# A change to a kernel

A Trainium2 kernel in raw Bass. Each change is traced through the code before it is run; then its result is given, and at the end why.

## The inputs

From the reference program:

~~~python
D_MODEL = 1024
BATCH = 1
SEQ = 1024
DEPTH = 1
DEC_BATCH = 1
DEC_SEQ = 32
PAST_LEN = 256
CHUNK = 64
MEM_LEN = 256
HG_HEADS = 4
HG_DIM = 128
HG_WIDTH = HG_HEADS * HG_DIM
FX_HEADS = 8
FX_DIM = 64
FX_WIDTH = FX_HEADS * FX_DIM
MIX_WIDTH = HG_WIDTH + FX_WIDTH
IN_COLS = 4 * HG_WIDTH + 3 * FX_WIDTH + FX_HEADS
Q_BLOCK = 128
XA_HEADS = 4
XA_DIM = D_MODEL // XA_HEADS
N_GROUPS = 4
EXPERTS_PER_GROUP = 8
N_EXPERTS = N_GROUPS * EXPERTS_PER_GROUP
TOP_K = 2
D_EXPERT = 512
ROW_BLOCK = 128
LN_EPS = 1e-5
RMS_EPS = 1e-6
DN_ALPHA = (2 * DEPTH) ** 0.25
DN_BETA = (8 * DEPTH) ** -0.25
kernel_name = 'hymba_style_hgrn2_fox_hmoe_stream_step'
F32 = jnp.float32
~~~

The reference program's inputs, by name, type and shape:

~~~text
x_prompt: float32 [1, 1024, 1024]
x_sample: float32 [1, 32, 1024]
cache_fox_k: float32 [1, 1, 256, 8, 64]
cache_fox_v: float32 [1, 1, 256, 8, 64]
cache_fox_logf: float32 [1, 1, 256, 8]
state_hgrn: float32 [1, 1, 4, 128, 128]
cache_mem_k: float32 [1, 1, 256, 4, 256]
cache_mem_v: float32 [1, 1, 256, 4, 256]
mem_prompt: float32 [1, 256, 1024]
w_in: float32 [1, 1024, 3592]
fox_fbias: float32 [1, 8]
hgrn_lb: float32 [2, 512]
hgrn_norm_g: float32 [1, 512]
w_out: float32 [1, 1024, 1024]
ln1_g: float32 [1, 1024]
ln1_b: float32 [1, 1024]
xa_wq: float32 [1, 1024, 1024]
xa_wk: float32 [1, 1024, 1024]
xa_wv: float32 [1, 1024, 1024]
xa_wo: float32 [1, 1024, 1024]
ln2_g: float32 [1, 1024]
ln2_b: float32 [1, 1024]
moe_w_group: float32 [1, 1024, 4]
moe_b_group: float32 [1, 4]
moe_w_expert: float32 [1, 1024, 32]
moe_b_expert: float32 [1, 32]
moe_w_gate: float32 [1, 32, 1024, 512]
moe_w_up: float32 [1, 32, 1024, 512]
moe_w_down: float32 [1, 32, 512, 1024]
ln3_g: float32 [1, 1024]
ln3_b: float32 [1, 1024]
~~~

## The kernel

This version passes the check below. Parts that the changes do not touch are left out, as marked.

~~~python
import numpy as np
import concourse.bass as bass
from concourse import mybir
from contextlib import ExitStack
F32 = mybir.dt.float32
I32 = mybir.dt.int32
U32 = mybir.dt.uint32
ALU = mybir.AluOpType
ACT = mybir.ActivationFunctionType
AX = mybir.AxisListType
P = 128
D = 1024
KD = D // P
SEQ, DEC = 1024, 32
T = SEQ + DEC
NT = (T + P - 1) // P
PAST, MEM = 256, 256
HH, HD = 4, 128
FH, FD = 8, 64
XH, XD = 4, 256
G, EG = 4, 8
NE = G * EG
DE = 512
KE = DE // P
C = 96
NS = C // 32
NOVER = (2 * T) // C
NB = NE + NOVER
ALPHA = 2.0 ** 0.25
LN_EPS, RMS_EPS = 1e-5, 1e-6
BANK = 512
BIG = 1.0e30
FAR = 65536.0
KX = FD + 2
ROUND = 1.5 * 2.0 ** 23
CLAMP = 80.0
THIRD = T // 3
TQ = T // 4
C_HG, C_FX = HH * HD, FH * FD
def rows_of(t):
    return P if t < NT - 1 else DEC
def cols_of(t):
    return slice(t * P, t * P + rows_of(t))
def build(nc, io):
    ctx = ExitStack()
    with ctx:
        def sem(name):
            return ctx.enter_context(nc.semaphore(name))
        NCONST = 2000
        consts = ctx.enter_context(nc.sbuf_tensor("consts", [P, NCONST], F32))
        cpos = [0]
        def const(n):
            a = cpos[0]
            cpos[0] += n
            assert cpos[0] <= NCONST, cpos[0]
            return consts[:, a:a + n]
# ... lines 57 to 60 left out
        before = const(P)
# ... lines 62 to 92 left out
        gate2 = const(2 * NS).rearrange("p (b a) -> p b a", a=NS)
# ... lines 94 to 96 left out
        ARENA = 51200
        arena = ctx.enter_context(nc.sbuf_tensor("arena", [P, ARENA], F32))
        XT, W, MIX = 0, KD * T, KD * T + 8192
        R = MIX + KD * T
        def at(a, n):
            assert a + n <= ARENA, (a, n)
            return arena[:, a:a + n]
        def view(_at, names, **n):
            size = 1
            for v in n.values():
                size *= v
            return at(_at, size).rearrange(f"p ({names}) -> p {names}", **n)
# ... lines 109 to 141 left out
        Q_IN, K_IN, Q_ALL, MIDDLE, K_END = range(5)
# ... lines 143 to 158 left out
        EXP = [0, 12288, 24576]
        gu = [view(a, "m k n", m=2, k=KD, n=DE) for a in EXP]
        wd = [view(a + 8192, "k n", k=KE, n=D) for a in EXP]
        xe = view(R + 11776, "a s n", a=2, s=NS, n=256)
        xeT = view(R + 13312, "a s k t", a=3, s=NS, k=KD, t=32)
        hh = view(R + 15616, "s n", s=NS, n=P)
        hhT = view(R + 16000, "a s k t", a=3, s=NS, k=KE, t=32)
        ye = [view(R + 17152 + 768 * a, "s n", s=NS, n=256) for a in range(3)]
        sg = view(R + 19456, "s n", s=NS, n=P)
        ln3_par = view(R + 23552, "i n", i=2, n=D)
        Y_TURNS = [(NE + 2 - i) // 3 for i in range(3)]
        rt = [R + 23552]
        def route(names, **n):
            size = 1
            for v in n.values():
                size *= v
            rt[0] += size
            return view(rt[0] - size, names, **n)
# ... lines 177 to 182 left out
        earlier = route("t n", t=NT + 1, n=NE)
        y_row = route("n a", n=NE, a=NS)
        rt[0] = R + 21504
        gl = route("t n", t=NT, n=G)
        gsel = route("t n", t=NT, n=G)
        big = [route("t n", t=NT, n=NE) for _ in range(4)]
        products = view(rt[0] - 3 * NT * NE, "k n", k=2 * NT, n=NE)
        chosen = route("k t n", k=2, t=NT, n=NE)
        first, second = chosen[:, 0], chosen[:, 1]
        vals = route("i t", i=18, t=NT)
        assert rt[0] <= R + 23552
        rt[0] = R + 19968
        overs = route("i e", i=4, e=NE)
        over3 = route("j e", j=NOVER, e=NE)
        gates = route("n a", n=NB, a=NS)
        tokq = route("n a", n=NB, a=NS)
        none_q = route("n a", n=NB, a=NS)
        assert rt[0] <= R + 21504
        rt[0] = R + 13312
        pick = route("k t r", k=2, t=NT, r=C)
        place = route("k t n", k=2, t=NT, n=2 * NB)
        assert rt[0] <= R + 17408
        g1 = view(0, "t n", t=NT, n=D)
        g2 = view(NT * D, "t n", t=NT, n=D)
        scrap = at(R + 9216, D)
        TAIL = [NT - 1] + list(range(NT - 1))
        psum = ctx.enter_context(nc.psum_tensor("psum", [P, 8 * BANK], F32))
        x2_dram = nc.dram_tensor("x2_rows", [T, D], F32, kind="Internal").ap()
        y_dram = nc.dram_tensor("y_blocks", [NB * C, D], F32, kind="Internal").ap()
# ... lines 212 to 247 left out
        places_ready, row_ready = sem("places_ready"), sem("row_ready")
# ... lines 249 to 254 left out
        g_exp, xt_ready, h_ready, y_ready = (sem(n) for n in ("g_exp", "xt_ready", "h_ready", "y_ready"))
        gate_ready = sem("gate_ready")
        o_w, o_down, o_x = ([sem(f"{n}{i}") for i in range(2)] for n in ("o_w", "o_down", "o_x"))
        o_xt, o_gu, o_h, o_dn, o_y = (sem(n) for n in ("o_xt", "o_gu", "o_h", "o_dn", "o_y"))
        places_stored = sem("places_stored")
        o_gate, o_out = sem("o_gate"), sem("o_out")
# ... lines 261 to 263 left out
        def banked(ps):
            return ps.rearrange("p (b n) -> p b n", n=BANK)[:, :, 0:THIRD]
        def thirds(x):
            return x.rearrange("p (b n) -> p b n", n=THIRD)
        jobs, bank_last, taken = {}, {}, {"act": 0, "dve": 0, "gate": 0, "exp": 0}
        def free_banks(pe, key, banks, consumer):
            need = {}
            for b in banks:
                if b in bank_last:
                    _, _, c, n = jobs[bank_last[b]]
                    need[c] = max(need.get(c, 0), n + 1)
            for c, n in need.items():
                pe.wait_ge(evac[c], n)
            if consumer is not None:
                enter_job(key, banks, consumer)
            return psum[:, banks[0] * BANK:(banks[-1] + 1) * BANK]
        def enter_job(key, banks, consumer):
            assert key not in jobs
            jobs[key] = (len(jobs) + 1, banks, consumer, taken[consumer])
            taken[consumer] += 1
            for b in banks:
                bank_last[b] = key
        def filled(eng, key):
            n, banks, _, _ = jobs[key]
            eng.wait_ge(pe_done, n)
            return psum[:, banks[0] * BANK:(banks[-1] + 1) * BANK]
        def wait_count(eng, s, n):
            if not (isinstance(n, int) and n == 0):
                eng.wait_ge(s, n)
        def emptied(eng, key):
            _, _, c, n = jobs[key]
            eng.wait_ge(evac[c], n + 1)
        used = {"act": 0, "dve": 0, "gate": 0, "exp": 0}
        def take(ins, key):
            _, _, c, n = jobs[key]
            assert used[c] == n, (key, used[c], n)
            used[c] += 1
            ins.then_inc(evac[c], 1)
        def chain_of(eng, s):
            n = [0]
            def link(ins):
                n[0] += 1
                ins.then_inc(s, 1)
                eng.wait_ge(s, n[0])
            return link
# ... lines 309 to 311 left out
        def halves(w):
            v = w.rearrange("(k p) n -> p k n", p=P)
            return v[:, 0:4, :], v[:, 4:8, :]
        def colhalf(w, s):
            return w.rearrange("(p k) n -> p k n", k=KD)[:, :, s * 512:(s + 1) * 512]
        W_ORDER = ["fk", "fq", "fv", "zi", "zf", "zq", "zg", "wo1", "wo0", "wk0", "wk1", "wv0", "wv1",
                   "wq0", "wq1", "xo1", "xo0"]
        W_LAST = {"fk": ("FK", NT - 1), "fq": ("FQ", 3), "fv": ("FV", NT - 2), "zf": ("ZF", 3, 2), "zq": ("ZQ", 3, 2),
# ... lines 320 to 322 left out
        def slot_of(name):
            return W_ORDER.index(name) % 2
        def weights(eng, name):
            n = W_ORDER.index(name)
            eng.wait_ge(w_loaded[n % 2], 16 * (n // 2 + 1))
            return wslot[n % 2]
        assert slot_of("wo0") == 0 and slot_of("xo0") == 0
        FOX = [([0, 1, NT - 1, 2, 3], 3, [[0], [1], [2]], 2),
               ([4, 5, 6, 7], 2, [[0, 1], [2, 3]], 2)]
        FOX_FIRST = [0, 5 * FH]
        FV_LATE = [1, NT - 1, 2, 3, 4, 5, 6, 7]
        FV_STEPS = [(0, s) for s in list(range(3 * FH)) + list(range(5 * FH - 4, 5 * FH)) + [5 * FH + 1, 5 * FH + 3]] \
            + [(1, 0), (1, 1)]
        assert FV_LATE[-1] == NT - 2 and len(FV_STEPS) == 4 * len(FV_LATE)
        def key_blocks(i, h):
            if i < NT - 1:
                return [(ka[0:KX, h, j * P:(j + 1) * P], fv[:, j, h * FD:(h + 1) * FD], P) for j in range(i + 1)]
            return [(kac[0:KX, h, j * P:(j + 1) * P], fvc[:, j, h * FD:(h + 1) * FD], P) for j in range(2)] + \
                [(ka[0:KX, h, SEQ:T], fv[0:DEC, NT - 1, h * FD:(h + 1) * FD], DEC)]
        def score_cols(i):
            return (i + 1) * P if i < NT - 1 else PAST + DEC
        HG = [(h, c) for h in range(HH) for c in range(NT)]
        HALVES = [(name, m, c, half) for name, m in
                  [(n, m) for m in range(HH) for n in ("ZF", "ZQ")] + [("ZG", m) for m in range(HH)]
                  for c in range(3) for half in range(2)]
        PER_HEAD = 12
        def hg_step(u):
            steps = [s for s in range(len(HG) + 2) if PER_HEAD + 5 + 4 * s // 3 == u]
            return steps[0] if steps else None
        def hg_head(u, r):
            h = (u - r) // PER_HEAD
            return h if (u - r) % PER_HEAD == 0 and 0 <= h < HH else None
        def third(c):
            return slice(c * THIRD, (c + 1) * THIRD)
        PAIR = [psum[:, 2 * i * BANK:2 * i * BANK + D] for i in range(4)]
        block = ctx.enter_context(nc.Block())
        @block.tensor
        def _(pe):
            mm = nc.tensor.matmul
            def turn(out, a):
                n = a.shape[0]
                return nc.tensor.transpose(out, a, ident[0:n, 0:n])
            def columns(key, banks, consumer, lhs, rhs):
                ps = free_banks(pe, key, banks, consumer)
                for k in range(KD):
                    for c in range(3):
                        last = mm(ps[:, c * BANK:c * BANK + THIRD], lhs(k), rhs[:, k, c * THIRD:(c + 1) * THIRD],
                                  start=(k == 0), stop=(k == KD - 1))
                last.then_inc(pe_done, 1)
            def rows(key, banks, consumer, lhs, rhs, n, width=512):
                ps = free_banks(pe, key, banks, consumer)
                q = width // 4
# ... lines 375 to 385 left out
            def turn_keys(key, banks, src, n, j):
                ps = free_banks(pe, key, banks, "act")
                for h in range(4):
                    last = turn(ps[0:FD, h * P:h * P + n], src[0:n, (4 * j + h) * FD:(4 * j + h + 1) * FD])
                last.then_inc(pe_done, 1)
# ... lines 391 to 531 left out
            def hg_state(h, c):
                return states[:, h % 2, {0: None, NT - 1: 9}.get(c, c), :] if c else None
            def hg_pe(s):
# ... lines 535 to 559 left out
                if 0 <= s - 2 < len(HG):
                    h, c = HG[s - 2]
                    n = rows_of(c)
                    A = hA[h % 2]
# ... lines 564 to 575 left out
            def next_bank():
                ring[0] += 1
                return ring[0] % 4
# ... lines 579 to 598 left out
            def turn_rows(key, banks, consumer, src, n, strided=True):
                ps = free_banks(pe, key, banks, consumer)
                for k in range(KD):
                    a = src[0:n, k:D:KD] if strided else src[0:n, k * P:(k + 1) * P]
                    last = turn(ps[:, k * P:k * P + n], a)
                last.then_inc(pe_done, 1)
# ... lines 605 to 741 left out
            B_U = [psum[:, a * BANK:(a + 2) * BANK] for a in (0, 2, 4)]
            B_Y = psum[:, 6 * BANK:8 * BANK]
            def gate_up(b, by_tile=False):
                for a in range(NS):
                    if by_tile and a < NS - 1:
                        pe.wait_ge(x0_ready, a + 1)
                    if by_tile and a == NS - 1:
                        pe.wait_ge(xt_ready, 1)
                    for k in range(KD):
                        for j in range(4):
                            out = B_U[b][32 * j:32 * j + 32, a * 256:(a + 1) * 256].rearrange("p (m n) -> p m n", m=2)
                            last = mm(out, xeT[:, b, a, k, :], gu[b][:, :, k, j * P:(j + 1) * P],
                                      start=(k == 0), stop=(k == KD - 1))
                return last
            def down(b):
                for a in range(NS):
                    for k in range(KE):
                        for j in range(4):
                            last = mm(B_Y[32 * j:32 * j + 32, a * 256:(a + 1) * 256], hhT[:, b, a, k, :],
                                      wd[b][:, k, j * 256:(j + 1) * 256], start=(k == 0), stop=(k == KE - 1))
                return last
            def step(e, r, turn_n, first=False):
                s, before_s = r % 3, (r - 1) % 3
                if not first:
                    pe.wait_ge(xt_ready, e + 1)
                pe.wait_ge(wg_in[s], 16 * (turn_n + r // 3) + 16)
                pe.wait_ge(wu_in[s], 16 * (turn_n + r // 3) + 16)
                gate_up(s, first).then_inc(gu_done, 1)
                if not first:
                    pe.wait_ge(h_ready, e)
                    pe.wait_ge(wd_in[before_s], 16 * (turn_n + (r - 1) // 3) + 16)
                    if not isinstance(e, int) or e > 1:
                        pe.wait_ge(y_ready, e - 1)
# ... lines 775 to 784 left out
            pe.wait_ge(tables_ready, 1)
            n_over = pe.value_load(over_i[0:1, NOVER:NOVER + 1], min_val=0, max_val=NOVER)
            O_Y = psum[:, 6 * BANK:8 * BANK]
            def spilled(j, b, turn_n):
                pe.wait_ge(o_xt, j + 1)
                pe.wait_ge(o_w[b], 32 * turn_n + 32)
                if isinstance(j, int):
                    pe.wait_ge(y_ready, NE - 1 + j)
                for a in range(NS):
                    for k in range(KD):
                        for q in range(4):
                            out = psum[32 * q:32 * q + 32, (3 * b + a) * BANK:(3 * b + a) * BANK + 256]
                            last = mm(out.rearrange("p (m n) -> p m n", m=2), xeT[:, b, a, k, :],
                                      gu[b][:, :, k, q * P:(q + 1) * P], start=(k == 0), stop=(k == KD - 1))
                    last.then_inc(o_gu, 1)
                pe.wait_ge(o_down[b], 16 * turn_n + 16)
                if isinstance(j, int) and j == 0:
                    pe.wait_ge(y_ready, NE)
                else:
                    pe.wait_ge(o_y, j)
                for a in range(NS):
                    pe.wait_ge(o_h, 3 * j + a + 1)
                    for k in range(KE):
                        for q in range(4):
                            last = mm(O_Y[32 * q:32 * q + 32, a * 256:(a + 1) * 256], hhT[:, b, a, k, :],
                                      wd[b][:, k, q * 256:(q + 1) * 256], start=(k == 0), stop=(k == KE - 1))
                    if a > 0:
                        last.then_inc(o_dn, 1)
            with pe.If(n_over > 0):
                spilled(0, 0, 0)
            with pe.If(n_over > 1):
                spilled(1, 1, 0)
            with pe.If(n_over > 2):
                with pe.Fori(1, NOVER // 2) as i:
                    for b in range(2):
                        with pe.If(2 * i + b < n_over):
# ... lines 821 to 832 left out
        def _(sp):
# ... lines 834 to 856 left out
            def store(dst, src, s=None):
                outs[0] += 16
                sp.dma_start(dst, src).then_inc(out_done, 16)
# ... lines 860 to 893 left out
            def state_load(h):
                sp.dma_start(states[:, h % 2, 9, :], state_src[h]).then_inc(state_in[h % 2], 16)
            def states_out(h):
                emptied(sp, ("DS", h * NT + NT - 1))
                sp.dma_start(io["state_p"][h], states[:, h % 2, 8, :]).then_inc(state_out[h % 2], 16)
                sp.dma_start(io["state_s"][h], states[:, h % 2, 0, :]).then_inc(state_out[h % 2], 16)
# ... lines 900 to 918 left out
            def rows_in(t):
                return io["x_prompt"][0, t * P:(t + 1) * P, :] if t < NT - 1 else io["x_sample"][0]
# ... lines 921 to 944 left out
            def x2_out(t):
                sp.wait_ge(ln_ready, NT + t + 1)
                sp.dma_start(x2_dram[t * P:t * P + rows_of(t), :], x2[0:rows_of(t), t, :]).then_inc(x2_stored, 16)
# ... lines 948 to 967 left out
            def dyn(w, e):
                return w[bass.ds(e, 1)].rearrange("a p k n -> (a p) k n")
            def load_gate_up(e, s):
                sp.wait_ge(gu_done, e - 2)
                sp.dma_start(gu[s][:, 0], dyn(gate_w, e)).then_inc(wg_in[s], 16)
                sp.dma_start(gu[s][:, 1], dyn(up_w, e)).then_inc(wu_in[s], 16)
            def load_down(e, s):
                sp.wait_ge(y_done, e - 2)
                sp.dma_start(wd[s], dyn(down_w, e)).then_inc(wd_in[s], 16)
# ... lines 977 to 984 left out
            sp.wait_ge(tables_ready, 1)
            n_over = sp.value_load(over_i[0:1, NOVER:NOVER + 1], min_val=0, max_val=NOVER)
            def spilled(j, b):
                e = sp.value_load(over_i[0:1, bass.ds(j, 1)], min_val=0, max_val=NE - 1)
                if isinstance(j, int):
                    sp.wait_ge(gu_done, NE - 1 + j)
                else:
                    sp.wait_ge(o_gu, 3 * j - 3)
                sp.dma_start(gu[b][:, 0], dyn(gate_w, e)).then_inc(o_w[b], 16)
                sp.dma_start(gu[b][:, 1], dyn(up_w, e)).then_inc(o_w[b], 16)
                if isinstance(j, int):
                    sp.wait_ge(y_done, NE - 1 + j)
                else:
                    sp.wait_ge(o_dn, 2 * j - 2)
                sp.dma_start(wd[b], dyn(down_w, e)).then_inc(o_down[b], 16)
            with sp.If(n_over > 0):
# ... lines 1001 to 1025 left out
        def _(act):
            A = nc.scalar.activation
            link = chain_of(act, act_chain)
            def copy_job(key, out, src):
                take(A(out, src, ACT.Copy), key)
            def turned_keys(key, dst, col, n, j):
                ps = filled(act, key).rearrange("p (h t) -> p h t", t=P)
                copy_job(key, dst[0:FD, 4 * j:4 * j + 4, col:col + n], ps[0:FD, :, 0:n])
# ... lines 1034 to 1090 left out
            def head_exp(h, piece):
# ... lines 1092 to 1102 left out
                elif piece == 3:
                    act.wait_ge(arg_in_ready, h + 1)
                    if h >= 2:
                        act.wait_ge(ro_ready, h - 1)
                    A(H[:, K_IN, :], H[:, Q_IN, :], ACT.Exp, scale=-1.0).then_inc(exp_done, 1)
                else:
                    A(H[:, Q_IN, :], H[:, Q_IN, :], ACT.Exp).then_inc(exp_done, 1)
            def hg_act(s):
                if s < len(HG):
                    n = rows_of(HG[s][1])
                    copy_job(("KE", s), keT[0:n, s % 3, :], filled(act, ("KE", s))[0:n, 0:P])
                if 0 <= s - 2 < len(HG):
                    h, c = HG[s - 2]
                    n = rows_of(c)
                    copy_job(("HO", s - 2), hq[:, h, c * P:c * P + n], filled(act, ("HO", s - 2))[:, 0:n])
                    if c == NT - 1:
                        act.wait_ge(evac["act"], jobs[("HO", s - 2)][3] + 1)
                        A(hA[h % 2][:, K_IN, :], hq[:, h, :], ACT.Square).then_inc(sq_ready, 1)
            act.wait_ge(fv_out, 32)
            for u, (name, m, c, half) in enumerate(HALVES):
                if half == 1:
# ... lines 1124 to 1130 left out
                    else:
                        if m:
                            act.wait_ge(gated, 3 * (m - 1) + c + 1)
                        A(tmp[:, third(c)], ps, ACT.Exp, scale=-1.0).then_inc(g_exped, 1)
                if hg_step(u) is not None:
                    hg_act(hg_step(u))
# ... lines 1137 to 1148 left out
                if h is not None:
# ... lines 1150 to 1153 left out
                    emptied(act, ("SS", h, 2))
                    A(root, root, ACT.Exp, scale=-0.5).then_inc(rms_ready, 1)
            def ln_scale(u, n):
                act.wait_ge(var_ready, u + 1)
                link(A(lnv[0:n, u % 2:u % 2 + 1], meanvar[0:n, u % 2, 1:2], ACT.Ln, bias=eps_ln[0:n, :]))
                A(rstd[0:n, u % 2:u % 2 + 1], lnv[0:n, u % 2:u % 2 + 1], ACT.Exp, scale=-0.5).then_inc(rstd_ready, 1)
            for i in range(2):
                act.wait_ge(state_out[i], 32 * HH // 2)
# ... lines 1162 to 1203 left out
            act.wait_ge(route_sum, 1)
            A(gl, gl, ACT.Exp).then_inc(route_exped, 1)
            A(vals[:, 4, :], vals[:, 4, :], ACT.Exp).then_inc(route_exped, 1)
            B_Y = psum[:, 6 * BANK:8 * BANK]
            gate_rows = [psum[:, a * BANK:a * BANK + NS * 256].rearrange("p (s m n) -> p s m n", m=2, n=P)[:, :, 0, :]
                         for a in (0, 2, 4)]
            def store_y(rows, slot, s):
                for q in range(4):
                    act.dma_start(rows[:, 256 * q:256 * q + 256].rearrange("(a t) n -> t a n", t=32),
                                  ye[slot][32 * q:32 * q + 32]).then_inc(s, 16)
            def y_rows(e, b, slot, turn_n):
                act.wait_ge(y_done, e + 1)
                act.wait_ge(gate_ready, e + 1)
                wait_count(act, y_out[slot], 16 * NS * turn_n)
                for a in range(NS):
                    last = A(ye[slot][:, a, :], B_Y[:, a * 256:(a + 1) * 256], ACT.Copy, scale=gate2[:, b, a:a + 1])
                last.then_inc(y_ready, 1)
            def act_step(e, r, turn_n):
                act.wait_ge(gu_done, e + 1)
                if not isinstance(e, int) or e > 0:
                    act.wait_ge(h_ready, e)
                A(sg, gate_rows[r % 3], ACT.Exp, scale=-1.0).then_inc(g_exp, 1)
                if not isinstance(e, int) or e > 0:
                    y_rows(e - 1, (r - 1) % 2, (r - 1) % 3, turn_n + (r - 1) // 3)
# ... lines 1228 to 1234 left out
            act.wait_ge(tables_ready, 1)
            n_over = act.value_load(over_i[0:1, NOVER:NOVER + 1], min_val=0, max_val=NOVER)
            O_Y = psum[:, 6 * BANK:8 * BANK]
            def spilled(j, b):
                if isinstance(j, int) and j == 0:
                    act.wait_ge(h_ready, NE)
                else:
                    act.wait_ge(o_h, 3 * j)
                for a in range(NS):
                    act.wait_ge(o_gu, 3 * j + a + 1)
                    A(sg[:, a, :], psum[:, (3 * b + a) * BANK:(3 * b + a) * BANK + P], ACT.Exp, scale=-1.0)\
                        .then_inc(g_exp, 1)
                act.wait_ge(o_gate, j + 1)
                act.wait_ge(o_dn, 2 * j + 1)
                if isinstance(j, int):
                    act.wait_ge(y_out[b], 16 * NS * Y_TURNS[b])
                for a in range(2):
                    A(ye[b][:, a, :], O_Y[:, a * 256:(a + 1) * 256], ACT.Copy, scale=gate2[:, b, a:a + 1])
                act.wait_ge(o_dn, 2 * j + 2)
                A(ye[b][:, 2, :], O_Y[:, 512:768], ACT.Copy, scale=gate2[:, b, 2:3]).then_inc(o_y, 1)
                act.wait_ge(o_y, j + 1)
                store_y(y_dram[bass.ds(j * C + NE * C, C), :], b, o_out)
                act.wait_ge(o_out, 64 * j + 64)
                A(lnv[:, 0:1], eps_ln, ACT.Copy)
            with act.If(n_over > 0):
                spilled(0, 0)
            with act.If(n_over > 1):
                spilled(1, 1)
            with act.If(n_over > 2):
                with act.Fori(1, NOVER // 2) as i:
                    for b in range(2):
                        with act.If(2 * i + b < n_over):
                            spilled(2 * i + b, b)
            for i in range(3):
                act.wait_ge(y_out[i], 16 * NS * Y_TURNS[i])
            A(rstd[:, 1:2], eps_ln, ACT.Copy).then_inc(fin_ready, 1)
            for u, t in enumerate(TAIL):
                n = rows_of(t)
# ... lines 1273 to 1275 left out
                link(A(scrap[0:n, :], y, ACT.Copy, accum_out=total))
                A(neg_mean, total, ACT.Copy, scale=-1.0 / D).then_inc(mean_ready, 1)
                act.wait_ge(mean_ready, u + 1)
                link(A(scrap[0:n, :], y, ACT.Square, bias=neg_mean, accum_out=squares))
                link(A(log_var, squares, ACT.Ln, bias=eps_ln[0:n, :], scale=1.0 / D))
                A(scale, log_var, ACT.Exp, scale=-0.5).then_inc(rstd_ready, 1)
        @block.vector
        def _(dve):
            V = nc.vector
            link = chain_of(dve, dve_chain)
            TS, TT, STT = V.tensor_scalar, V.tensor_tensor, V.scalar_tensor_tensor
            def copy_job(key, out, src):
                take(V.tensor_copy(out, src), key)
            def copy_rows(key, out, n):
                ps = filled(dve, key)
                if n == DEC:
                    for j in range(4):
                        last = V.tensor_copy(out[:, j * P:(j + 1) * P], ps[DEC * j:DEC * j + DEC, 0:P])
                    take(last, key)
                else:
                    copy_job(key, out, ps[0:n, :])
# ... lines 1297 to 1314 left out
            dve.wait_ge(evac["dve"], jobs[("FF",)][3] + 1)
            STT(ffe[0:FH, :], ffz[0:FH, :], -1.0, ffz[0:FH, :], ALU.mult, ALU.min).then_inc(ff_nabs, 1)
            dve.wait_ge(ff_logged, 1)
            STT(fflf[0:FH, :], ffz[0:FH, :], 0.0, ffe[0:FH, :], ALU.min, ALU.subtract).then_inc(logf_ready, 1)
            dve.wait_ge(logf_ready, 1)
            dve.wait_ge(cache_loaded, 16 * 3)
# ... lines 1321 to 1323 left out
            def running(out, src, start):
                keep = one_col[0:FH, :].to_broadcast([FH, src.shape[1]])
                return V.tensor_tensor_scan(out, keep, src, start, ALU.mult, ALU.add)
# ... lines 1327 to 1329 left out
            link(TS(dc[0:FH, :], dc[0:FH, :], -1.0, None, ALU.mult))
            TS(ffe[0:FH, :], ffz[0:FH, :], -1.0, None, ALU.mult).then_inc(decay_ready, 1)
            copy_job(("FV", 0), fv[:, 0, :], filled(dve, ("FV", 0)))
            lf_ps = filled(dve, ("LF",))
# ... lines 1334 to 1382 left out
            def forget_third(h, c):
                f = hk[:, h % 2, third(c)]
                emptied(dve, ("ZF", h, c))
                link(TS(f, f, 1.0, None, ALU.add))
                link(V.reciprocal(f, f))
                last = TS(f, f, lb1[:, h:h + 1], lb[:, h:h + 1], ALU.mult, ALU.add)
                if c == 2:
                    last.then_inc(f_ready, 1)
            def keys_and_sums(h):
                k = hk[:, h % 2, :]
                dve.wait_ge(f_logged, h + 1)
                TS(k, k, -1.0, 1.0, ALU.mult, ALU.add).then_inc(k_ready, 1)
                for c in range(NT):
                    b = hb[:, h % 2, cols_of(c)]
                    last = V.tensor_tensor_scan(b, one_col.to_broadcast([P, rows_of(c)]), b, 0.0, ALU.mult, ALU.add)
                last.then_inc(b_ready, 1)
            def middle_arg(h):
                dve.wait_ge(b_ready, h + 1)
                if h >= 2:
                    dve.wait_ge(pe_done, jobs[("HO", (h - 2) * NT + NT - 1)][0])
                b = hb[:, h % 2, 0:SEQ].rearrange("p (c l) -> p c l", l=P)
                o = hA[h % 2][:, MIDDLE, 0:SEQ].rearrange("p (c l) -> p c l", l=P)
                mid = b[:, :, 63:64].to_broadcast([P, 8, 64])
                TT(o[:, :, 0:64], mid, b[:, :, 0:64], ALU.subtract)
                TT(o[:, :, 64:P], b[:, :, 64:P], mid, ALU.subtract).then_inc(arg_mid_ready, 1)
            def clamp_arg(h):
                dve.wait_ge(arg_in_taken, h + 1)
                a = hA[h % 2][:, Q_IN, :]
                TS(a, a, CLAMP, -CLAMP, ALU.min, ALU.max).then_inc(arg_in_ready, 1)
            def query(h, piece):
                H = hA[h % 2]
                emptied(dve, ("ZQ", h, 2))
                dve.wait_ge(exp_done, 5 * h + (1, 2, 5)[piece])
                if piece == 0:
                    o = H[:, MIDDLE, 0:SEQ].rearrange("p (c l) -> p c l", l=P)[:, :, 64:P]
                    q = hq[:, h, 0:SEQ].rearrange("p (c l) -> p c l", l=P)[:, :, 64:P]
                    TT(o, o, q, ALU.mult)
                elif piece == 1:
                    TT(H[:, Q_ALL, :], H[:, Q_ALL, :], hq[:, h, :], ALU.mult)
                else:
                    TT(H[:, Q_IN, :], H[:, Q_IN, :], hq[:, h, :], ALU.mult).then_inc(hA_dve, 1)
            def read_out(h):
                dve.wait_ge(rms_ready, h + 1)
                TT(hq[:, h, :], hq[:, h, :], hA[h % 2][:, K_IN, :], ALU.mult).then_inc(ro_ready, 1)
                dve.wait_ge(ro_ready, h + 1)
            def gate_third(m, c):
                g = tmp[:, third(c)]
                dve.wait_ge(g_exped, 3 * m + c + 1)
                link(TS(g, g, 1.0, None, ALU.add))
                link(V.reciprocal(g, g))
                ps = filled(dve, ("ZG", m, c))[:, 0:THIRD]
                take(STT(g, ps, gain[:, m:m + 1], g, ALU.mult, ALU.mult), ("ZG", m, c))
                emptied(dve, ("ZG", m, c))
            def gate_head(m, c):
                last = TT(mixT[:, m, third(c)], mixT[:, m, third(c)], tmp[:, third(c)], ALU.mult)
                last.then_inc(gated, 1)
            def hg_dve(s):
# ... lines 1440 to 1448 left out
                if 0 <= s - 1 < len(HG):
                    h, c = HG[s - 1]
                    ps = filled(dve, ("DS", s - 1))
                    S = states[:, h % 2]
# ... lines 1453 to 1499 left out
            def norm(u, t, g, b):
                n = rows_of(t)
                y = x1[0:n, t, :]
                V.bn_stats(stats[0:n, u % 2, 0:6], y[:, 0:512])
                link(V.bn_stats(stats[0:n, u % 2, 6:12], y[:, 512:D]))
                V.bn_aggr(meanvar[0:n, u % 2, :], stats[0:n, u % 2, :]).then_inc(var_ready, 1)
                dve.wait_ge(var_ready, u + 1)
                STT(y, y, meanvar[0:n, u % 2, 0:1], g[0:n, :], ALU.subtract, ALU.mult).then_inc(normed, 1)
                dve.wait_ge(normed, u + 1)
                dve.wait_ge(rstd_ready, u + 1)
                STT(y, y, rstd[0:n, u % 2:u % 2 + 1], b[0:n, :], ALU.mult, ALU.add).then_inc(ln_ready, 1)
            dve.wait_ge(lnp_loaded, 64)
            for t in range(NT):
# ... lines 1513 to 1527 left out
                def up(x, n):
                    return x[:, t].unsqueeze(2).to_broadcast([P, nt, n])
                def along(x, n):
                    return x.unsqueeze(1).to_broadcast([P, nt, n])
# ... lines 1532 to 1567 left out
            for s in range(NT + 4):
                if s < NT:
                    n = rows_of(s)
                    ps = filled(dve, ("XS", s)).rearrange("p (h m) -> p h m", m=MEM)
                    link(V.tensor_reduce(xmx[0:n, s % 2, :], ps[0:n, :, :], AX.X, ALU.max, negate=True))
                    TS(xmx[0:n, s % 2, :], xmx[0:n, s % 2, :], XD ** -0.5, None, ALU.mult).then_inc(xmax_ready, 1)
                    emptied(dve, ("XS", s))
                    link(V.reciprocal(xrv[0:n, s % 2, :], xsm[0:n, s % 2, :]))
# ... lines 1576 to 1610 left out
            RR, OO, EE, TA, TB_ = (vals[:, i:i + 2, :].rearrange("p k t -> p (k t)") for i in (5, 7, 9, 13, 15))
            kt = chosen.rearrange("p k t n -> p (k t) n")
            def of_chosen(src, dst):
                link(TT(products, kt, src.unsqueeze(1).to_broadcast([P, 2 * NT, NE]), ALU.mult))
                link(V.tensor_reduce(dst, products, AX.X, ALU.add))
            of_chosen(e_iota, EE)
            rk = filled(dve, ("RK",))
            V.tensor_copy(overs[:, 0, :], rk[:, NT * NE:(NT + 1) * NE])
            copy_job(("RK",), v, rk[:, 0:NT * NE].rearrange("p (t n) -> p t n", n=NE))
            dve.wait_ge(evac["dve"], jobs[("RK",)][3] + 1)
            cnt, ovn, oend, ost = (overs[:, i, :] for i in range(4))
            link(TS(ovn, cnt, 1.0 / C, -(C / 2 + 0.5) / C, ALU.mult, ALU.add))
            link(TS(ovn, ovn, ROUND, -ROUND, ALU.add, ALU.add))
            link(TS(ovn, ovn, 0.0, None, ALU.max))
            link(V.tensor_tensor_scan(oend, one_col.to_broadcast([P, NE]), ovn, 0.0, ALU.mult, ALU.add))
            link(TT(ost, oend, ovn, ALU.subtract))
            link(TT(products.rearrange("p (k t) n -> p k t n", k=2), chosen, v.unsqueeze(1).to_broadcast([P, 2, NT, NE]), ALU.mult))
            link(V.tensor_reduce(RR, products, AX.X, ALU.add))
            of_chosen(ost, OO)
            link(TS(TB_, RR, 1.0 / C, -(C / 2 - 0.5) / C, ALU.mult, ALU.add))
            link(TS(TB_, TB_, ROUND, -ROUND, ALU.add, ALU.add))
            STT(RR, TB_, -float(C), RR, ALU.mult, ALU.add).then_inc(places_ready, 1)
            link(TS(TA, TB_, 1.0, None, ALU.is_ge))
            link(TT(OO, OO, TB_, ALU.add))
            link(STT(OO, OO, float(NE - 1), EE, ALU.add, ALU.subtract))
            link(TT(OO, OO, TA, ALU.mult))
            link(TT(EE, EE, OO, ALU.add))
            dve.wait_ge(places_ready, 1)
            for k, (E, GG) in enumerate(((E1, GA), (E2, GB))):
                for t0, t1 in ((0, NT - 1), (NT - 1, NT)):
                    n, nt = rows_of(t0), t1 - t0
                    def along(x):
                        return x[0:n, t0:t1].unsqueeze(2).to_broadcast([n, nt, NB])
# ... lines 1644 to 1675 left out
            def silu_up(b, n):
                TS(sg, sg, 1.0, None, ALU.add).then_inc(silu_step, 1)
                dve.wait_ge(silu_step, n + 1)
                V.reciprocal(sg, sg).then_inc(silu_step, 1)
                dve.wait_ge(silu_step, n + 2)
                TT(sg, sg, halves_of[b][:, :, 0, :], ALU.mult).then_inc(silu_step, 1)
                dve.wait_ge(silu_step, n + 3)
                TT(hh, sg, halves_of[b][:, :, 1, :], ALU.mult).then_inc(silu_step, 1)
                dve.wait_ge(silu_step, n + 4)
            def turn_h(b):
                return V.transpose(hhT[:, b], hh.rearrange("p s (d k) -> p s k d", k=KE))
            def turn_x(b, s):
                return V.transpose(xeT[:, s], xe[:, b].rearrange("p s (d k) -> p s k d", k=KD))
            def x_turned(e, r, turn_n):
                dve.wait_ge(xe_in[r % 2], 16 * NS * (turn_n + (r + 1) // 2))
                if not isinstance(e, int) or e > 2:
                    dve.wait_ge(gu_done, e - 2)
                turn_x(r % 2, r % 3).then_inc(xt_ready, 1)
            def dve_expert(e, r, turn_n, last_one=False):
                b, s = r % 2, r % 3
                if not last_one:
                    x_turned(e + 1, r + 1, turn_n)
                dve.wait_ge(g_exp, e + 1)
                silu_up(s, 4 * e)
                if not isinstance(e, int) or e > 2:
                    dve.wait_ge(y_done, e - 2)
                turn_h(s).then_inc(h_ready, 1)
                if not isinstance(e, int) or e > 1:
                    dve.wait_ge(y_ready, e - 1)
                V.tensor_copy(gate2[:, b:b + 1, :], gates[:, bass.ds(e, 1), :]).then_inc(gate_ready, 1)
            for a in range(NS):
                dve.wait_ge(x0_in[a], 16)
                V.transpose(xeT[:, 0, a], xe[:, 0, a].rearrange("p (d k) -> p k d", k=KD))\
                    .then_inc(x0_ready if a < NS - 1 else xt_ready, 1)
            for e in range(7):
                dve_expert(e, e, 0)
            with dve.Fori(1, (NE - 2) // 6) as i:
                for r in range(1, 7):
                    dve_expert(6 * i + r, r, 3 * i)
            dve_expert(NE - 1, NE - 1, 0, last_one=True)
            n_over = dve.value_load(over_i[0:1, NOVER:NOVER + 1], min_val=0, max_val=NOVER)
            def spilled(j, b, turn_n):
                dve.wait_ge(o_x[b], 16 * NS * turn_n + 16 * NS)
                turn_x(b, b).then_inc(o_xt, 1)
                if isinstance(j, int):
                    dve.wait_ge(y_ready, NE - 1 + j)
                    dve.wait_ge(y_done, NE - 1 + j)
                else:
                    dve.wait_ge(o_y, j - 1)
                    dve.wait_ge(o_dn, 2 * j - 2)
                V.tensor_copy(gate2[:, b:b + 1, :], gates[:, bass.ds(j + NE, 1), :]).then_inc(o_gate, 1)
                for a in range(NS):
                    n, s_a = 12 * j + 4 * NE + 4 * a, sg[:, a, :]
                    gate, up = (psum[:, (3 * b + a) * BANK + m * P:(3 * b + a) * BANK + m * P + P] for m in range(2))
                    dve.wait_ge(g_exp, 3 * j + NE + a + 1)
                    TS(s_a, s_a, 1.0, None, ALU.add).then_inc(silu_step, 1)
                    dve.wait_ge(silu_step, n + 1)
                    V.reciprocal(s_a, s_a).then_inc(silu_step, 1)
                    dve.wait_ge(silu_step, n + 2)
                    TT(s_a, s_a, gate, ALU.mult).then_inc(silu_step, 1)
                    dve.wait_ge(silu_step, n + 3)
                    TT(hh[:, a, :], s_a, up, ALU.mult).then_inc(silu_step, 1)
                    dve.wait_ge(silu_step, n + 4)
                    V.transpose(hhT[:, b, a], hh[:, a, :].rearrange("p (d k) -> p k d", k=KE)).then_inc(o_h, 1)
            with dve.If(n_over > 0):
                spilled(0, 0, 0)
# ... lines 1742 to 1750 left out
            for u in range(NT + 2):
                if u < NT:
# ... lines 1753 to 1759 left out
                    else:
                        dve.wait_ge(pair_ready, u)
                        pair = PAIR[u % 4][0:n, :]
                    STT(y, y, ALPHA, pair, ALU.mult, ALU.add).then_inc(sum_ready, 1)
                if 1 <= u <= NT:
                    t = TAIL[u - 1]
# ... lines 1766 to 1777 left out
        def _(pool):
            Q = nc.gpsimd
# ... lines 1780 to 1824 left out
            def keys(h):
                H = hA[h % 2]
                o = H[:, MIDDLE, 0:SEQ].rearrange("p (c l) -> p c l", l=P)[:, :, 0:64]
                k = hk[:, h % 2, 0:SEQ].rearrange("p (c l) -> p c l", l=P)[:, :, 0:64]
                pool.wait_ge(exp_done, 5 * h + 1)
                Q.tensor_tensor(o, o, k, ALU.mult)
                pool.wait_ge(exp_done, 5 * h + 3)
                Q.tensor_tensor(H[:, K_END, :], H[:, K_END, :], hk[:, h % 2, :], ALU.mult)
                pool.wait_ge(exp_done, 5 * h + 4)
                Q.tensor_tensor(H[:, K_IN, :], H[:, K_IN, :], hk[:, h % 2, :], ALU.mult).then_inc(hA_pool, 1)
# ... lines 1835 to 1847 left out
            link(Q.memset(pick[:, 1, NT - 1, :], 0.0))
            pool.wait_ge(places_ready, 1)
            for t in range(NT):
                n = rows_of(t)
# ... lines 1852 to 1854 left out
            pool.wait_ge(tables_ready, 1)
            y_quarters = y_dram.rearrange("t (q n) -> (t q) n", q=4)
            def scatter(e):
                pool.wait_ge(y_ready, e + 1)
                for a in range(NS):
                    pool.indirect_dma_start(out=y_quarters,
                                            out_offset=bass.IndirectOffsetOnAxis(ap=y_idx[:, e, a:a + 1], axis=0),
                                            in_=ye[e % 3][:, a, :], in_offset=None,
                                            bounds_check=4 * NE * C - 1, oob_is_err=False).then_inc(y_out[e % 3], 16)
            x2_quarters = x2_dram.rearrange("t (q n) -> (t q) n", q=4)
            def gather(e, b, done):
                for a in range(NS):
                    pool.indirect_dma_start(out=xe[:, b, a, :], out_offset=None, in_=x2_quarters,
                                            in_offset=bass.IndirectOffsetOnAxis(ap=tok_idx[:, e, a:a + 1], axis=0),
                                            bounds_check=4 * T - 1, oob_is_err=False)\
                        .then_inc(done[a], 16)
            for e in range(NE):
                if e == 2:
# ... lines 1873 to 1875 left out
                if e >= 2:
                    pool.wait_ge(xt_ready, e - 1)
                gather(e, e % 2, [xe_in[e % 2]] * NS if e else x0_in)
                if e >= 5:
                    scatter(e - 5)
            n_over = pool.value_load(over_i[0:1, NOVER:NOVER + 1], min_val=0, max_val=NOVER)
            for j in range(NOVER):
                if j == 2:
                    for e in range(NE - 3, NE):
                        scatter(e)
                with pool.If(n_over > j):
                    if j < 2:
                        pool.wait_ge(xt_ready, NE - 1 + j)
                    else:
                        pool.wait_ge(o_xt, j - 1)
                    gather(NE + j, j % 2, [o_x[j % 2]] * NS)
                if j < 2:
                    scatter(NE - 5 + j)
            pool.wait_ge(fin_ready, 1)
            for t in TAIL:
                n = rows_of(t)
                for k, gathered in enumerate((g1, g2)):
                    pool.indirect_dma_start(out=gathered[0:n, t, :], out_offset=None, in_=y_dram,
                                            in_offset=bass.IndirectOffsetOnAxis(ap=dest_i[0:n, k, t:t + 1], axis=0))\
                        .then_inc(g_in[t], 16)
_INS = ["x_prompt", "x_sample", "cache_fox_k", "cache_fox_v", "cache_fox_logf", "state_hgrn", "cache_mem_k",
# ... lines 1902 to 1904 left out
_OUTS = [("y_p", (SEQ, D)), ("y_s", (DEC, D)), ("fox_k_p", (SEQ, C_FX)), ("fox_v_p", (SEQ, C_FX)),
         ("logf_p", (SEQ, FH)), ("state_p", (HH, HD, HD)), ("mem_k", (MEM, D)), ("mem_v", (MEM, D)),
         ("fox_k_s", (DEC, C_FX)), ("fox_v_s", (DEC, C_FX)), ("logf_s", (DEC, FH)), ("state_s", (HH, HD, HD))]
_SHAPES = [(1, SEQ, D), (1, DEC, D), (1, 1, SEQ, FH, FD), (1, 1, SEQ, FH, FD), (1, 1, SEQ, FH), (1, 1, HH, HD, HD),
           (1, 1, MEM, XH, XD), (1, 1, MEM, XH, XD), (1, 1, DEC, FH, FD), (1, 1, DEC, FH, FD), (1, 1, DEC, FH),
           (1, 1, HH, HD, HD)]
def kernel(**inputs):
# ... lines 1912 to 1915 left out
    for name in _INS:
        a = np.ascontiguousarray(inputs[name])
        arrays[f"in_{name}"] = a
        io[name] = nc.dram_tensor(f"in_{name}", a.shape, mybir.dt.from_np(a.dtype), kind="ExternalInput").ap()
    for name, shape in _OUTS:
        io[name] = nc.dram_tensor(f"out_{name}", shape, F32, kind="ExternalOutput").ap()
# ... lines 1922 to 1925 left out
~~~

## The check

Each version is built for the chip and then run in the instruction-level simulator with its race detector on. The run must end, and the outputs must be finite and agree with the reference within bounds. A version can fail by a data race, a semaphore race, a deadlock, NaN or inf, wrong values, a read of memory that it has not written, or a refusal by the build. The simulator fills memory that was never written with NaN and refuses most reads of bytes that still belong to an earlier tile.

## Change 1, to the kernel above

~~~diff
--- before.py
+++ after.py
@@ -24,7 +24,8 @@
 KE = DE // P
 C = 96
 NS = C // 32
-NOVER = (2 * T) // C
+OVER_ROWS = C - 32
+NOVER = 32
 NB = NE + NOVER
 ALPHA = 2.0 ** 0.25
 LN_EPS, RMS_EPS = 1e-5, 1e-6
@@ -193,7 +194,7 @@
         assert rt[0] <= R + 23552
         rt[0] = R + 19968
         overs = route("i e", i=4, e=NE)
-        over3 = route("j e", j=NOVER, e=NE)
+        over3 = view(R + 21504 + 2 * NT * G, "j e", j=NOVER, e=NE)
         gates = route("n a", n=NB, a=NS)
         tokq = route("n a", n=NB, a=NS)
         none_q = route("n a", n=NB, a=NS)
@@ -989,7 +990,7 @@
                 if isinstance(j, int):
                     sp.wait_ge(gu_done, NE - 1 + j)
                 else:
-                    sp.wait_ge(o_gu, 3 * j - 3)
+                    sp.wait_ge(o_gu, 2 * j - 2)
                 sp.dma_start(gu[b][:, 0], dyn(gate_w, e)).then_inc(o_w[b], 16)
                 sp.dma_start(gu[b][:, 1], dyn(up_w, e)).then_inc(o_w[b], 16)
                 if isinstance(j, int):
@@ -1207,10 +1208,6 @@
             B_Y = psum[:, 6 * BANK:8 * BANK]
             gate_rows = [psum[:, a * BANK:a * BANK + NS * 256].rearrange("p (s m n) -> p s m n", m=2, n=P)[:, :, 0, :]
                          for a in (0, 2, 4)]
-            def store_y(rows, slot, s):
-                for q in range(4):
-                    act.dma_start(rows[:, 256 * q:256 * q + 256].rearrange("(a t) n -> t a n", t=32),
-                                  ye[slot][32 * q:32 * q + 32]).then_inc(s, 16)
             def y_rows(e, b, slot, turn_n):
                 act.wait_ge(y_done, e + 1)
                 act.wait_ge(gate_ready, e + 1)
@@ -1239,21 +1236,23 @@
                 if isinstance(j, int) and j == 0:
                     act.wait_ge(h_ready, NE)
                 else:
-                    act.wait_ge(o_h, 3 * j)
-                for a in range(NS):
-                    act.wait_ge(o_gu, 3 * j + a + 1)
+                    act.wait_ge(o_h, 2 * j)
+                for a in (1, 2):
+                    act.wait_ge(o_gu, 2 * j + a)
                     A(sg[:, a, :], psum[:, (3 * b + a) * BANK:(3 * b + a) * BANK + P], ACT.Exp, scale=-1.0)\
                         .then_inc(g_exp, 1)
                 act.wait_ge(o_gate, j + 1)
                 act.wait_ge(o_dn, 2 * j + 1)
                 if isinstance(j, int):
                     act.wait_ge(y_out[b], 16 * NS * Y_TURNS[b])
-                for a in range(2):
-                    A(ye[b][:, a, :], O_Y[:, a * 256:(a + 1) * 256], ACT.Copy, scale=gate2[:, b, a:a + 1])
+                A(ye[b][:, 1, :], O_Y[:, 256:512], ACT.Copy, scale=gate2[:, b, 1:2])
                 act.wait_ge(o_dn, 2 * j + 2)
                 A(ye[b][:, 2, :], O_Y[:, 512:768], ACT.Copy, scale=gate2[:, b, 2:3]).then_inc(o_y, 1)
                 act.wait_ge(o_y, j + 1)
-                store_y(y_dram[bass.ds(j * C + NE * C, C), :], b, o_out)
+                rows = y_dram[bass.ds(j * C + NE * C + 32, OVER_ROWS), :]
+                for q in range(4):
+                    act.dma_start(rows[:, 256 * q:256 * q + 256].rearrange("(a t) n -> t a n", t=32),
+                                  ye[b][32 * q:32 * q + 32, 1:3]).then_inc(o_out, 16)
                 act.wait_ge(o_out, 64 * j + 64)
                 A(lnv[:, 0:1], eps_ln, ACT.Copy)
             with act.If(n_over > 0):
@@ -1619,7 +1618,7 @@
             copy_job(("RK",), v, rk[:, 0:NT * NE].rearrange("p (t n) -> p t n", n=NE))
             dve.wait_ge(evac["dve"], jobs[("RK",)][3] + 1)
             cnt, ovn, oend, ost = (overs[:, i, :] for i in range(4))
-            link(TS(ovn, cnt, 1.0 / C, -(C / 2 + 0.5) / C, ALU.mult, ALU.add))
+            link(TS(ovn, cnt, 1.0 / OVER_ROWS, 0.5 - (C + 0.5) / OVER_ROWS, ALU.mult, ALU.add))
             link(TS(ovn, ovn, ROUND, -ROUND, ALU.add, ALU.add))
             link(TS(ovn, ovn, 0.0, None, ALU.max))
             link(V.tensor_tensor_scan(oend, one_col.to_broadcast([P, NE]), ovn, 0.0, ALU.mult, ALU.add))
@@ -1627,9 +1626,10 @@
             link(TT(products.rearrange("p (k t) n -> p k t n", k=2), chosen, v.unsqueeze(1).to_broadcast([P, 2, NT, NE]), ALU.mult))
             link(V.tensor_reduce(RR, products, AX.X, ALU.add))
             of_chosen(ost, OO)
-            link(TS(TB_, RR, 1.0 / C, -(C / 2 - 0.5) / C, ALU.mult, ALU.add))
+            link(TS(TB_, RR, 32.0, 1.0 / OVER_ROWS, ALU.max, ALU.mult))
+            link(TS(TB_, TB_, 0.5 / OVER_ROWS - 1.0, None, ALU.add))
             link(TS(TB_, TB_, ROUND, -ROUND, ALU.add, ALU.add))
-            STT(RR, TB_, -float(C), RR, ALU.mult, ALU.add).then_inc(places_ready, 1)
+            STT(RR, TB_, -float(OVER_ROWS), RR, ALU.mult, ALU.add).then_inc(places_ready, 1)
             link(TS(TA, TB_, 1.0, None, ALU.is_ge))
             link(TT(OO, OO, TB_, ALU.add))
             link(STT(OO, OO, float(NE - 1), EE, ALU.add, ALU.subtract))
@@ -1715,8 +1715,8 @@
             dve_expert(NE - 1, NE - 1, 0, last_one=True)
             n_over = dve.value_load(over_i[0:1, NOVER:NOVER + 1], min_val=0, max_val=NOVER)
             def spilled(j, b, turn_n):
-                dve.wait_ge(o_x[b], 16 * NS * turn_n + 16 * NS)
-                turn_x(b, b).then_inc(o_xt, 1)
+                dve.wait_ge(o_x[b], 32 * turn_n + 32)
+                V.transpose(xeT[:, b, 1:3], xe[:, b, 1:3].rearrange("p s (d k) -> p s k d", k=KD)).then_inc(o_xt, 1)
                 if isinstance(j, int):
                     dve.wait_ge(y_ready, NE - 1 + j)
                     dve.wait_ge(y_done, NE - 1 + j)
@@ -1862,8 +1862,8 @@
                                             in_=ye[e % 3][:, a, :], in_offset=None,
                                             bounds_check=4 * NE * C - 1, oob_is_err=False).then_inc(y_out[e % 3], 16)
             x2_quarters = x2_dram.rearrange("t (q n) -> (t q) n", q=4)
-            def gather(e, b, done):
-                for a in range(NS):
+            def gather(e, b, done, tiles=range(NS)):
+                for a in tiles:
                     pool.indirect_dma_start(out=xe[:, b, a, :], out_offset=None, in_=x2_quarters,
                                             in_offset=bass.IndirectOffsetOnAxis(ap=tok_idx[:, e, a:a + 1], axis=0),
                                             bounds_check=4 * T - 1, oob_is_err=False)\
@@ -1888,7 +1888,7 @@
                         pool.wait_ge(xt_ready, NE - 1 + j)
                     else:
                         pool.wait_ge(o_xt, j - 1)
-                    gather(NE + j, j % 2, [o_x[j % 2]] * NS)
+                    gather(NE + j, j % 2, [o_x[j % 2]] * NS, (1, 2))
                 if j < 2:
                     scatter(NE - 5 + j)
             pool.wait_ge(fin_ready, 1)
~~~

### Trace

1. The diff, hunk by hunk.
 - Constants: `OVER_ROWS` = 64, `NOVER` 22 to 32, so `NB` 54 to 64.
 - Arena: `over3` leaves the `R + 19968` run and lies at `R + 21504 + 2 * NT * G`.
 - SP `spilled`: gate/up reload waits `o_gu` at `2 * j - 2`.
 - ACT: `store_y` removed.
 - ACT `spilled`: `o_h` at `2 * j`, loop `a in (1, 2)` with `o_gu` at `2 * j + a`, two `g_exp` increments, `ye[b][:, 1:3]` stored to 64 rows.
 - DVE routing: new scale and bias for `ovn`, `TB_` and `RR`.
 - DVE `spilled`: `o_x` at `32 * turn_n + 32`, transpose of tiles 1 and 2 only.
 - Pool: `gather` takes `tiles`, with `(1, 2)` for spilled blocks.
 - No hunk lies between the arena hunk (old line 193) and old line 989, so the PE program keeps its text.

2. Space.
 - `overs` takes 4*32 = 128 columns. `gates`, `tokq` and `none_q` take 64*3 = 192 each, 576 in all. The sum of 704 is under the 1536 allowed by `assert rt[0] <= R + 21504`.
 - `pick` takes 2*9*96 = 1728 and `place` 2*9*128 = 2304. The sum of 4032 is under 4096, so `assert rt[0] <= R + 17408` holds with 64 columns left.
 - The growth of the tables in `consts` sits in omitted lines 62 to 92 and is not judged.

3. `over3` covers R + 21576 to R + 22600, while `big` covers R + 21576 to R + 22728. Is a live member of `big` overwritten? The writes and reads of `over3` are in omitted lines 1644 to 1675. The printed lines neither confirm nor refute a conflict, so this stays open.

4. Routing arithmetic.
 - `ovn`: cnt = 96 gives 1.5 + 0.5 - 1.5078 = 0.492, rounded to 0. 97 gives 0.508, rounded to 1. 160 gives 1.492, rounded to 1. 161 gives 2. cnt = 0 gives about -1 and is raised to 0.
 - `TB_`: r = 0 is raised to 32, giving 0.5 + 0.0078 - 1 = -0.492, rounded to 0. r = 95 gives 0.492, rounded to 0. r = 96 gives 0.508, rounded to 1, and `RR` becomes 96 - 64 = 32. r = 159 gives 1.492, rounded to 1, and `RR` = 95.
 - Spilled rows therefore occupy places 32 to 95, which are tiles 1 and 2 of a block. This agrees with the store start `j * C + NE * C + 32`.

5. Is 32 a large enough bound? The block sum over k overflowing experts is at most (2112 - 33k)/64. One expert holds at most 1056 rows, giving 15 blocks. For k = 2 the formula gives less than 32. `NOVER` = 32 suffices, and `Fori(1, NOVER // 2)` covers j = 2 to 31.

6. Gather count. Pool issues two gathers of 16 on `o_x[j % 2]` per block, so 32. DVE waits `32 * turn_n + 32`, which is the full count for `turn_n` = 0. The transpose reads and writes `1:3` only. `xeT[:, b, 0]` keeps values from an ordinary expert, written long before. A PE read of it meets old but written data.

7. PE `spilled`, unchanged, for j = 0, b = 0. The loop `for a in range(NS)` writes banks `(3 * b + a)`: 0, then 1, then 2. Each tile ends with `last.then_inc(o_gu, 1)`:
 - a = 0, bank 0 complete: `o_gu` = 1
 - a = 1, bank 1 complete: `o_gu` = 2
 - a = 2, bank 2 complete: `o_gu` = 3

 The new ACT loop was written for two increments per block, but there are three.

8. ACT at j = 0. For a = 1 it executes `act.wait_ge(o_gu, 2 * j + a)`, which is `o_gu >= 1`, and then reads `psum[:, (3 * b + a) * BANK...` = bank 1. The value 1 is reached when the bank 0 matmuls finish. Does another wait hold this read until bank 1 is complete? The only earlier one is `act.wait_ge(h_ready, NE)`, which DVE raises for expert 31 and which says nothing of the spilled matmuls. No wait stands on PE between tiles a = 0 and a = 1 either. PE therefore goes straight on to the 32 matmuls of bank 1 while ACT reads columns 0 to 127 of bank 1. This is an unordered write and read of the same bytes and the same bank. The Trainium skill's PSUM page says that two engines in one bank and quadrant at once are a collision, which the chip does not arbitrate.

9. a = 2 is off by one in the same way. ACT waits `o_gu >= 2`, which says bank 1 is done, and reads bank 2 while PE writes it. At j = 1 ACT would wait for 3 and 4, although the block's tiles 1 and 2 finish at 5 and 6. The offset widens with j.

10. DVE `spilled` still runs `for a in range(NS)` with `g_exp` at `3 * j + NE + a + 1`: 33, 34, 35 for j = 0. ACT's ordinary experts end at 32, and the spilled block adds only two, reaching 34. DVE passes a = 0 and a = 1, raising `o_h` to 2, then waits for 35.

11. What follows on the other engines? PE passes down tile 0 at `o_h` 1 and tile 1 at `o_h` 2. It increments `o_dn` to 1 and waits for `o_h` 3. ACT passes `o_dn >= 1`, copies tile 1, then waits for `o_dn >= 2`. DVE needs ACT's next `g_exp`, ACT needs PE's `o_dn`, and PE needs DVE's third `o_h`. The cycle is closed: a hang in the first spilled block, after the access of step 8.

12. The store itself: `rows` has 64 rows, `(a t)` with t = 32 gives a = 2, and the source `ye[b][32 * q:32 * q + 32, 1:3]` is 32 by 2 by 256. The shapes agree. Four DMAs of 16 give 64 per block, matching `64 * j + 64`. The removed `store_y` had its printed use only in `spilled`; lines 1228 to 1234 are left out. This place shows no fault, but it is not reached.

13. Is a spilled block reached? `with pe.If(n_over > 0)` decides at run time. 2112 assignments over 32 experts average 66, and an expert needs 97 to spill. A routing over 4 groups of 8 is likely to be uneven enough, but the printed lines do not give the counts. With none, steps 8 to 11 never run.

14. Weighing: the PE program and the DVE inner loop still work in three tiles while ACT counts two. The first consequence in time is ACT's exponential on bank 1 at `o_gu >= 1`, concurrent with PE's writes of that bank. The hang of step 11 is equally certain but comes later, at ACT's wait for `o_dn` 2. The forecast is a data race on PSUM bank 1 between TensorE and ScalarE in spilled block 0, with deadlock as the second candidate.

Verdict before the run: it fails with a data race (chance of passing: 4 in 100).

### Result

The version failed with a data race.

~~~text
PsumBankConflict: PSUM bank conflict (core 0): Activation READ(psum) and the earlier PE WRITE(psum) both use PSUM bank 1, partitions 0-31, and nothing orders them: the earlier instruction is PE instruction #7744 and engine Activation is only synchronized with PE instructions through #7735.
Prior Instruction I-4940 :  PE Matmult out=[dt.float32@psum_set+512:[[4096, 32], [1, 256]]] in=[dt.float32@arena_set+1024:[[51200, 128], [4096, 2], [1, 128]], dt.float32@arena_set+38720:[[51200, 128], [1, 32]]] start_tensor_calc=False stop_tensor_calc=False tile_size=(128, 32) tile_position=(0, 0) 
Current Instruction I-7149 : ACT Activation wait:S[o_gu]>=1 out=[dt.float32@arena_set+44672:[[51200, 128], [1, 128]]] in=[dt.float32@psum_set+512:[[4096, 128], [1, 128]], 0, -1, 0] func=ActivationFunctionType.Exp  update:S[g_exp]++1
~~~

## Trying a fix

Steps 7 and 8 found this fault: PE #7744 is a bank 1 matmul of block 0, and ACT's `S[o_gu]>=1` covers PE only through #7735, before it. Steps 9 to 11 show the same three-tile slip in PE's `o_h` waits and DVE's counts.

~~~diff
--- before.py
+++ after.py
@@ -792,5 +792,5 @@
                 if isinstance(j, int):
                     pe.wait_ge(y_ready, NE - 1 + j)
-                for a in range(NS):
+                for a in (1, 2):
                     for k in range(KD):
                         for q in range(4):
@@ -804,6 +804,6 @@
                 else:
                     pe.wait_ge(o_y, j)
-                for a in range(NS):
-                    pe.wait_ge(o_h, 3 * j + a + 1)
+                for a in (1, 2):
+                    pe.wait_ge(o_h, 2 * j + a)
                     for k in range(KE):
                         for q in range(4):
@@ -1725,8 +1725,8 @@
                     dve.wait_ge(o_dn, 2 * j - 2)
                 V.tensor_copy(gate2[:, b:b + 1, :], gates[:, bass.ds(j + NE, 1), :]).then_inc(o_gate, 1)
-                for a in range(NS):
-                    n, s_a = 12 * j + 4 * NE + 4 * a, sg[:, a, :]
+                for a in (1, 2):
+                    n, s_a = 8 * j + 4 * NE + 4 * a - 4, sg[:, a, :]
                     gate, up = (psum[:, (3 * b + a) * BANK + m * P:(3 * b + a) * BANK + m * P + P] for m in range(2))
-                    dve.wait_ge(g_exp, 3 * j + NE + a + 1)
+                    dve.wait_ge(g_exp, 2 * j + NE + a)
                     TS(s_a, s_a, 1.0, None, ALU.add).then_inc(silu_step, 1)
                     dve.wait_ge(silu_step, n + 1)
~~~

Block j then raises `o_gu`, `g_exp` and `o_h` to `2 * j + 2` (plus `NE` for `g_exp`), `silu_step` by 8 and `o_dn` by 2, so every printed wait names its own tile. For j = 0, DVE waits for `g_exp` 33 and 34, and `n` starts at 128. The left-out loop calls likely pass only j, b and the turn. The main remaining risk is wrong values from `over3` over `big`, or from left-out index tables, which the race could have hidden. Chance of passing: 88 in 100.

The patched version passed the check.

The run confirms that the three-tile counts were the fault, and the patched version ends without a hang and without a complaint about `over3` over `big`; it was not run on a chip. The patch cures the fault and gives up no part of the change: PE and DVE now work on tiles 1 and 2, as ACT, Pool and the SP waits already assumed. The three hunks ran together, so none is proven alone. That the loop calls pass j, b and the turn was a guess at left-out lines.

## Why change 1 failed

The deciding rule, from the code, is that a semaphore value does not order the producing engine's work that comes after the increment which reaches that value. Before the change ACT waited for `3 * j + a + 1`, so for 2 before it read bank 1, and that protected the same matmuls. The Trainium skill's PSUM page adds that TensorE writing and ScalarE reading one bank and quadrant together raise `PSUM_COLLISION` and mostly return wrong data, so a chip would be harmed too whenever the accesses overlap.

The trace in hindsight. The forecast was right, by the real cause. Steps 7 and 8 decided it, and they hold. The result settles the doubt of step 13, since a spilled block was reached. The hang of steps 10 and 11 follows from the printed counts but was not run; the patched version does not have it. Step 3 rested on left-out lines, and the pass shows no checker complaint about `over3`. The trace did not take up the SP wait `2 * j - 2`: at j = 2 it asks for 2 while block 0 finishes at 3, so `gu` could be reloaded early. That too was not run and is gone in the patched version.

To carry over. When a change alters the number of tiles in a per-block loop shared by several engines, recount the increments per block of each semaphore on the producing engine, including engines the diff leaves untouched, and match each wait to the tile its value completes.
